# A change to a kernel

A Trainium2 kernel in Tile. Each change is traced through the code before it is run; then its result is given, and at the end why.

## The inputs

From the reference program:

~~~python
D_MODEL = 1024
BATCH = 1
SEQ = 1024
DEPTH = 1
N_MIXERS = 4
QBLOCK = 128
NORM_EPS = 1e-6
NEG_BIG = -1e30
F32 = jnp.float32
DA_HEADS = 8
DA_HEAD_DIM = 64
DA_IN_WIDTH = 3 * DA_HEADS * 2 * DA_HEAD_DIM
NSA_HEADS = 16
NSA_KV_GROUPS = 2
NSA_HEAD_DIM = 64
NSA_QBLOCK = 64
CMP_BLOCK = 32
CMP_STRIDE = 16
CMP_HIDDEN = 256
SEL_BLOCK = 64
N_SELECT = 8
WINDOW = 512
NSA_IN_WIDTH = NSA_HEADS * NSA_HEAD_DIM + 6 * NSA_KV_GROUPS * NSA_HEAD_DIM + 3 * NSA_HEADS
GDN_HEADS = 8
GDN_HEAD_DIM = 128
GDN_CHUNK = 64
GDN_IN_WIDTH = 4 * GDN_HEADS * GDN_HEAD_DIM + 2 * GDN_HEADS
CONV_WIDTH = 4
LRU_WIDTH = D_MODEL
LRU_BLOCKS = 4
LRU_C = 8.0
N_GROUPS = 4
EXPERTS_PER_GROUP = 4
N_EXPERTS = N_GROUPS * EXPERTS_PER_GROUP
TOP_K_IN_GROUP = 2
D_EXPERT = 512
kernel_name = 'hybrid_interleaved_diffattn_nsa_gdn_rglru_hmoe'
~~~

The reference program's inputs, by name, type and shape:

~~~text
x: float32 [1, 1024, 1024]
norm_mix: float32 [1, 1024]
norm_ffn: float32 [1, 1024]
da_w_in: float32 [1, 1024, 3072]
da_q_norm: float32 [1, 64]
da_k_norm: float32 [1, 64]
da_lambda_q1: float32 [1, 64]
da_lambda_k1: float32 [1, 64]
da_lambda_q2: float32 [1, 64]
da_lambda_k2: float32 [1, 64]
da_subln: float32 [1, 128]
da_w_out: float32 [1, 1024, 1024]
nsa_w_in: float32 [0, 1024, 1840]
nsa_q_norm: float32 [0, 64]
nsa_k_norm: float32 [0, 3, 64]
nsa_cmp_pos: float32 [0, 2, 32, 64]
nsa_cmp_w1: float32 [0, 2, 2048, 256]
nsa_cmp_w2: float32 [0, 2, 256, 64]
nsa_w_out: float32 [0, 1024, 1024]
gdn_w_in: float32 [0, 1024, 4112]
gdn_conv_w: float32 [0, 4, 3072]
gdn_a_log: float32 [0, 8]
gdn_dt_bias: float32 [0, 8]
gdn_out_norm: float32 [0, 128]
gdn_w_out: float32 [0, 1024, 1024]
lru_w_in: float32 [0, 1024, 2048]
lru_conv_w: float32 [0, 4, 1024]
lru_conv_b: float32 [0, 1024]
lru_w_a: float32 [0, 4, 256, 256]
lru_b_a: float32 [0, 1024]
lru_w_x: float32 [0, 4, 256, 256]
lru_b_x: float32 [0, 1024]
lru_lambda: float32 [0, 1024]
lru_w_out: float32 [0, 1024, 1024]
moe_w_group: float32 [1, 1024, 4]
moe_b_group: float32 [1, 4]
moe_w_router: float32 [1, 1024, 16]
moe_b_router: float32 [1, 16]
moe_w_gate: float32 [1, 16, 1024, 512]
moe_w_up: float32 [1, 16, 1024, 512]
moe_w_down: float32 [1, 16, 512, 1024]
~~~

## The kernel

This version passes the check below. Parts that the changes do not touch are left out, as marked.

~~~python
from contextlib import ExitStack
import concourse.bass as bass
import concourse.tile as tile
from concourse import mybir
from concourse._compat import with_exitstack
F32 = mybir.dt.float32
F32R = mybir.dt.float32r
BF = mybir.dt.bfloat16
I32 = mybir.dt.int32
AF = mybir.ActivationFunctionType
OP = mybir.AluOpType
AX = mybir.AxisListType
PSUM = bass.MemoryType.PSUM
DRAM = bass.MemoryType.DRAM
T = 1024
D = 1024
H = 8
NT = T // 128
NK = D // 128
LAMBDA_INIT = 0.2
EPS = 1e-6
NE = 16
FE = 512
CAP = 140
REM = CAP - 128
XW = D + NE
RSQRT_MAGIC = 0x5F3759DF
@with_exitstack
def trunk_layer_kernel(ctx, tc, a, out):
    nc = tc.nc
    vec, act, pool, pe, sp = nc.vector, nc.scalar, nc.gpsimd, nc.tensor, nc.sync
    ctx.enter_context(tc.manual_schedule())
    cst = ctx.enter_context(tc.tile_pool(name="cst", bufs=1))
    dram = ctx.enter_context(tc.tile_pool(name="dram", bufs=1, space=DRAM))
    def f(ap):
        return ap.bitcast(F32)
    uid = [0]
    def rsqrt(src, n, pl, tag, eng=None, bufs=2):
        eng = eng or pool
        t = pl.tile([128, 2, n], F32, name="rs_" + tag, bufs=bufs)
        y, u = t[:, 0], t[:, 1]
        eng.tensor_scalar(y.bitcast(I32), src.bitcast(I32), -0.5, float(RSQRT_MAGIC), op0=OP.mult, op1=OP.add)
        for _ in range(3):
            eng.tensor_mul(u, y, y)
            if eng is pool:
                eng.tensor_mul(u, u, src)
                eng.tensor_scalar(u, u, -0.5, 1.5, op0=OP.mult, op1=OP.add)
                eng.tensor_mul(y, y, u)
            else:
# ... lines 50 to 55 stand in the diff
                       base=0, channel_multiplier=-1)
    o_dram = dram.tile([H - 2, 128, T], F32, name="o_dram")
    xn_dram = dram.tile([T, XW], F32, name="xn_dram")
    xin = a["x"].rearrange("b (t p) d -> (b t) p d", p=128)
    w_in = a["da_w_in"].rearrange("o (c p) (s h e) -> p (o c) s h e", p=128, s=3, h=H)
    big = ctx.enter_context(tc.tile_pool(name="big", bufs=1))
    wp = ctx.enter_context(tc.tile_pool(name="wp", bufs=11))
    def big_tile(shape, dt, name, apart=False):
        return big.tile(shape, dt, name=name, tag="b8x" if apart else "b8", bufs=2 if apart else 6)
    def w_tile(shape, dt, name):
        return wp.tile(shape, dt, name=name, tag="w")
    rt = ctx.enter_context(tc.tile_pool(name="rt", bufs=1))
    wr = rt.tile([128, NK, 20], F32, name="wr")
    b20 = rt.tile([128, 20], F32, name="b20")
    gcol = rt.tile([128, NK], F32, name="gcol")
    ramp = rt.tile([128, 4], F32, name="ramp")
# ... lines 72 to 77 stand in the diff
    thr = rt.tile([128, 8], F32, name="thr")
    rank1 = rt.tile([128, NT, NE], F32, name="rank1")
    cnt1 = rt.tile([128, NE], F32, name="cnt1")
    ia = rt.tile([128, NE, 4], F32, name="ia")
    ir = rt.tile([128, 4, 4], F32, name="ir")
    gidx = rt.tile([128, NE + 4], I32, name="gidx")
    sidx = rt.tile([128, NE + 4], I32, name="sidx")
    nround = rt.tile([128, 1], I32, name="nround")
    def routing_constants():
        with nc.allow_non_contiguous_dma(reason="small vectors"):
            sp.dma_start(gcol, a["norm_ffn"].rearrange("o (c p) -> p (o c)", p=128))
            sp.dma_start(wr[:, :, 0:4], a["moe_w_group"].rearrange("o (c p) g -> p (o c) g", p=128))
            sp.dma_start(wr[:, :, 4:20], a["moe_w_router"].rearrange("o (c p) g -> p (o c) g", p=128))
            for n, lo, k in (("moe_b_group", 0, 4), ("moe_b_router", 4, 16)):
                sp.dma_start(b20[:, lo:lo + k], bass.AP(tensor=a[n].tensor, offset=a[n].offset,
                                                          ap=[[0, 128], [1, k]]))
        pool.tensor_mul(wr, wr, gcol[:, :, None].to_broadcast([128, NK, 20]))
# ... lines 95 to 100 stand in the diff
        pool.memset(ones, 1.0)
        pool.affine_select(before, ones, pattern=[[1, 128]], compare_op=OP.is_gt, fill=0.0,
                           base=0, channel_multiplier=-1)
        pool.memset(rmask, 1.0)
        pool.affine_select(rmask, rmask, pattern=[[-REM, 4]], compare_op=OP.is_ge, fill=0.0,
                           base=0, channel_multiplier=1)
        pool.affine_select(rmask, rmask, pattern=[[REM, 4]], compare_op=OP.is_ge, fill=0.0,
                           base=REM - 1, channel_multiplier=-1)
        pool.iota(tokp[:, :, 0], pattern=[[1, NT]], base=0, channel_multiplier=0, **imp)
        pool.iota(tokp[:, :, 1], pattern=[[0, NT]], base=0, channel_multiplier=1, **imp)
        pool.memset(tokp[:, :, 2:4], 1.0)
        pool.memset(cnt1, 1.0)
    order = [4 * j + b for b in range(4) for j in range(4)]
    FIRST, REST = order[:2], (range(1, 4), range(5, NE))
    def index_masks(t):
        pm = w_tile([128, NE * CAP], BF, "pm")
        def main(e):
            vec.tensor_scalar(pm[:, e * 128:e * 128 + 128], slot1[:, :128], rank1[:, t, e:e + 1], None,
                              op0=OP.is_equal)
        def rem():
            vec.tensor_tensor(pm[:, NE * 128:].rearrange("p (b j s) -> p b j s", b=4, j=4),
                              slot1[:, None, None, 128:].to_broadcast([128, 4, 4, REM]),
                              rank1[:, t].rearrange("p (j b) -> p b j", b=4)[:, :, :, None].to_broadcast([128, 4, 4, REM]),
                              op=OP.is_equal)
        return pm, [lambda e=e: main(e) for e in FIRST] + [rem] + [lambda e=e: main(e) for r in REST for e in r]
    def index_add(t, pm, ps_pool, tag, first, part=None, bufs=1):
        ps = ps_pool.tile([128, NE + 4, 4], F32, name="ix", tag=tag, bufs=bufs)
        parts = {None: [range(NE)], 0: [range(e, e + 1) for e in FIRST], 1: REST}[part]
# ... lines 129 to 131 left out
        if part != 1:
            for b in range(4):
                m = NE * 128 + b * 4 * REM
                pe.matmul(ps[:4 * REM, NE + b], lhsT=pm[:, m:m + 4 * REM], rhs=tokp[:, t], start=True, stop=True)
        if first:
            vec.tensor_copy(ia, ps[:, :NE])
            vec.tensor_copy(ir[:4 * REM], ps[:4 * REM, NE:])
            return
        for r in parts:
            es = slice(r[0], r[-1] + 1)
            vec.tensor_add(ia[:, es], ps[:, es], ia[:, es])
        if part != 1:
            vec.tensor_add(ir[:4 * REM], ps[:4 * REM, NE:], ir[:4 * REM])
    def gather_index(lo, hi):
        src, p = (ia[:, lo:hi], 128) if hi <= NE else (ir, 4 * REM)
        u = rt.tile([128, NE], F32, name="ixu", bufs=2)[:p, :hi - lo]
        vec.scalar_tensor_tensor(u, src[:p, :, 0], 128.0, src[:p, :, 1], op0=OP.mult, op1=OP.add)
        vec.tensor_copy(gidx[:p, lo:hi], u)
    def scatter_index():
        for p, lo, n, src in ((128, 0, NE, ia), (4 * REM, NE, 4, ir)):
            u = rt.tile([128, 2, NE], F32, name="ixs", bufs=2)
            tok, d = u[:p, 0, :n], u[:p, 1, :n]
            vec.scalar_tensor_tensor(tok, src[:p, :, 0], 128.0, src[:p, :, 1], op0=OP.mult, op1=OP.add)
            vec.tensor_scalar(d, src[:p, :, 2], dump[:p, 1:2], dump[:p, 0:1], op0=OP.mult, op1=OP.add)
# ... lines 156 to 158 left out
    psS = es_ps.enter_context(tc.tile_pool(name="psS", bufs=2, space=PSUM))
    psQ = es_ps.enter_context(tc.tile_pool(name="psQ", bufs=1, space=PSUM))
    att = es_att.enter_context(tc.tile_pool(name="att", bufs=1))
    bias = att.tile([128, T], F32, name="bias")
    pool.iota(bias, pattern=[[1, T]], base=-(T - 128), channel_multiplier=-1,
              allow_small_or_imprecise_dtypes=True)
    pool.affine_select(bias, bias, pattern=[[-1, T]], compare_op=OP.is_ge, fill=-1e30,
                       base=T - 128, channel_multiplier=1)
# ... lines 167 to 177 left out
    def split_w(h, c):
# ... lines 179 to 184 left out
        act.activation(wh, r, AF.Copy, scale=g)
        vec.scalar_tensor_tensor(wl, r, g, f(wh), op0=OP.mult, op1=OP.subtract)
    xt, RX = {}, {}
    def load_x(t):
        xt[t] = w_tile([128, D], F32, "xraw")
        sp.dma_start(xt[t], xin[t])
    def norm_x(tiles, eng):
        n = len(tiles)
        ss = att.tile([128, 2], F32, name="ssx", bufs=2)[:, :n]
        for i, t in enumerate(tiles):
            sq = att.tile([128, D], F32, name="sqx", tag="pdT", bufs=2)
            act.activation(sq, xt[t], AF.Square, accum_out=ss[:, i:i + 1])
        eng.tensor_scalar(ss, ss, 1.0 / D, EPS, op0=OP.mult, op1=OP.add)
        r = rsqrt(ss, n, att, f"x{n}", eng, 8)
        for i, t in enumerate(tiles):
            RX[t] = r[:, i:i + 1]
    def transpose_x(t):
        x = xt[t]
        hT[t] = big_tile([128, 2, NK, 128], F32R, "hT", t < 2)
        both = []
        if t % 2 and t < 4:
            p8 = psS.tile([128, NK, 128], F32, name="tp8", tag="sc")
        for g in range(2):
            ps = p8[:, 4 * g:4 * g + 4] if t % 2 and t < 4 else psQ.tile([128, 4, 128], F32, name="tp", bufs=2)
# ... lines 209 to 212 left out
        for ps, hh, hl in both:
            act.activation(hh, ps, AF.Copy)
        for ps, hh, hl in both:
            vec.tensor_sub(hl, ps, f(hh))
    gm8 = att.tile([NK, 128], F32, name="gm8")
    sp.dma_start(gm8, a["norm_mix"].rearrange("o (c p) -> (o c) p", p=128))
    gm = att.tile([128, NK], F32, name="gm")
# ... lines 220 to 224 left out
    for al in ALS:
        for c in range(2):
            other = slice(64 * (1 - c), 64 * (2 - c))
            vec.tensor_scalar(al[other, c], ident[other, None, :].to_broadcast([64, 2, 128]), 0.0, None, op0=OP.mult)
    QK, SS = {}, {}
    LEAD = 4
    def qkv(h, t, part):
        if part == 0:
            if h == 0 and t < LEAD and t % 2:
                qkv.ps = psQ.tile([128, 384], F32, name="qkv", tag="po", bufs=1)
            elif (8 * h + t >= LEAD and (t - LEAD) % NT in (0, 2)):
                qkv.ps = psS.tile([128, 384], F32, name="qkv", tag="sc")
            else:
                qkv.ps = psQ.tile([128, 384], F32, name="qkv", tag="qkv", bufs=1)
        ps = qkv.ps
# ... lines 240 to 243 left out
        if part == 1:
            rs = RX[t]
# ... lines 246 to 249 left out
            act.activation(qk.rearrange("p a b -> p (a b)"), ps[:, :256], AF.Copy, scale=rs)
            v = att.tile([128, 2, 128], F32R, name="vHL", bufs=13)
            vb = att.tile([128, 128], BF, name="vb", bufs=13)
            VV[h, t] = v, vb
            act.activation(v[:, 0], ps[:, 256:], AF.Copy, scale=rs)
            vec.scalar_tensor_tensor(v[:, 1], ps[:, 256:], rs, f(v[:, 0]), op0=OP.mult, op1=OP.subtract)
            sq = att.tile([128, 4, 64], F32, name="sqk")
            act.activation(sq.rearrange("p a b -> p (a b)"), qk.rearrange("p a b -> p (a b)"), AF.Square)
            vec.tensor_reduce(SS[h, t // 2][:, t % 2], sq, axis=AX.X, op=OP.add)
            act.activation(vb, f(v[:, 0]), AF.Copy)
    QN = {}
    def qk_norm(h, p):
        ss = SS.pop((h, p)).rearrange("p a b -> p (a b)")
        pool.tensor_scalar(ss, ss, 1.0 / 64, EPS, op0=OP.mult, op1=OP.add)
        rs = rsqrt(ss, 8, att, "qk").rearrange("p (a b) -> p a b", a=2)
# ... lines 265 to 267 left out
        for j in range(2):
            pool.tensor_mul(qn[:, j], qk[:, j], rs[:, j][:, :, None].to_broadcast([128, 4, 64]))
    def qk_transpose(h, p):
# ... lines 271 to 276 left out
        q, k = (psQ.tile([128, 2, 128], F32, name="tp", bufs=2) for _ in range(2))
# ... lines 278 to 283 left out
        half = slice(0, 64), slice(64, 128)
        def kmt(part, c):
            return km[part, c, 2 * p * 128:(2 * p + 2) * 128].rearrange("p (j n) -> p j n", j=2)
        for c, (a, b) in enumerate((half, half[::-1])):
            act.activation(kmt(a, c), k[a], AF.Copy)
        for c, (a, b) in enumerate((half, half[::-1])):
            act.activation(ahp[a, c], q[a], AF.Copy, scale=gq[a, 0:1])
        for c, (a, b) in enumerate((half, half[::-1])):
            vec.tensor_sub(kmt(b, c), k[a], f(kmt(a, c)))
        for c, (a, b) in enumerate((half, half[::-1])):
            vec.scalar_tensor_tensor(alp[a, c], q[a], gq[a, 0:1], f(ahp[a, c]), op0=OP.mult, op1=OP.subtract)
            act.activation(ahp[b, c], f(ahp[a, c]), AF.Copy)
    S, SC, PDT, OU, SM = {}, {}, {}, {}, {}
    def scores(h, t):
# ... lines 298 to 302 left out
        if h not in SM:
            SM[h] = att.tile([128, NT, 4], F32, name="sm", bufs=2)
        sm = SM[h][:, t]
        nm = att.tile([128, 2], F32, name="nm", bufs=2)
        tiles = []
        for c in range(2):
            if n == 2 or c == 0:
                p2 = psS.tile([128, 2, 512], F32, name="sc")
            ps = p2 if n == 2 else p2[:, c:c + 1]
            tiles.append(ps)
            for k in range(n):
                ks = slice(k * wc, (k + 1) * wc)
# ... lines 315 to 317 left out
    def biased(h, t, c):
        st, sm, nm, tiles, n, wc, w = SC[h, t]
        sv = st[c][:, :w].rearrange("p (n w) -> p n w", n=n)
        bv = bias[:, T - w:].rearrange("p (n w) -> p n w", n=n)
        vec.tensor_tensor_reduce(sv, tiles[c][:, :n, :wc], bv, -1.0, 3e38, OP.add, OP.min, nm[:, c:c + 1])
    def expo(h, t, c):
        st, sm, nm, tiles, n, wc, w = SC[h, t]
        act.activation(st[c][:, :w], st[c][:, :w], AF.Exp, scale=-1.0, bias=nm[:, c:c + 1],
                       accum_out=sm[:, c:c + 1])
    def combine(h, t):
        st, sm, nm, tiles, n, wc, w = SC.pop((h, t))
        vec.reciprocal(sm[:, 2:3], sm[:, 1:2])
        vec.scalar_tensor_tensor(sm[:, 3:4], sm[:, 0:1], nlam, sm[:, 2:3], op0=OP.mult, op1=OP.mult)
        vec.scalar_tensor_tensor(st[0][:, :w], st[1][:, :w], sm[:, 3:4], st[0][:, :w],
                                 op0=OP.mult, op1=OP.add)
    def pd_transpose(h, t):
        st = S.pop((h, t))
        ph = att.tile([128, NT, 128], F32R, name="pdH", tag="pdT", bufs=2)
        pl = att.tile([128, NT, 128], BF, name="pdL", bufs=2)
        PDT[h, t] = ph, pl
        for g in range(0, t + 1, 4):
            n = min(4, t + 1 - g)
            ps = psQ.tile([128, 4, 128], F32, name="tp", tag="po" if t < 4 else "tp", bufs=1 if t < 4 else 2)
            for k in range(n):
                pe.transpose(ps[:, k], st[:, (g + k) * 128:(g + k + 1) * 128], ident)
            act.activation(ph[:, g:g + n], ps[:, :n], AF.Copy)
            vec.tensor_sub(pl[:, g:g + n], ps[:, :n], f(ph[:, g:g + n]))
    def pv(h, t):
        if h not in OU:
            OU[h] = {}, att.tile([128, NT], F32, name="sso", bufs=2)
# ... lines 348 to 351 left out
        ps = psQ.tile([128, 2, 128], F32, name="po", bufs=1)
# ... lines 353 to 364 left out
        vec.tensor_reduce(o, ps.rearrange("p a b -> p b a"), axis=AX.X, op=OP.add)
# ... lines 366 to 368 left out
    def o_norm(h):
        ou, sso = OU[h]
        sm = SM.pop(h)
        e = att.tile([128, 2, NT], F32, name="epso")
        pool.tensor_mul(e[:, 0], sm[:, :, 0], sm[:, :, 0])
        pool.tensor_scalar(e[:, 0], e[:, 0], EPS, None, op0=OP.mult)
        pool.tensor_scalar(e[:, 1], sso, 1.0 / 128, None, op0=OP.mult)
        pool.tensor_add(e[:, 0], e[:, 0], e[:, 1])
        r = rsqrt(e[:, 0], NT, att, "o")
        for g in range(2):
            pool.tensor_mul(ou[g], ou[g], r[:, 4 * g:4 * g + 4, None].to_broadcast([128, 4, 128]))
    def o_transpose(h):
        ou, sso = OU.pop(h)
        oT = att.tile([128, T], F32, name="oT")
        for g in range(2):
            ps = psQ.tile([128, 4, 128], F32, name="tp", bufs=2)
            for k in range(4):
                pe.transpose(ps[:, k], ou[g][:, k], ident)
            act.activation(oT[:, 512 * g:512 * g + 512], ps.rearrange("p a b -> p (a b)"), AF.Copy,
                           scale=sub08)
# ... lines 389 to 391 left out
    wo, ot, xr, ORAW = {}, {}, {}, {}
    w_out = a["da_w_out"].rearrange("o (c p) d -> p (o c) d", p=128)
    o_view = o_dram.rearrange("h e t -> e h t")
    def load_gain():
        R["gain"] = w_tile([128, D], F32, "gffn")
        g = a["norm_ffn"]
        sp.dma_start(R["gain"], bass.AP(tensor=g.tensor, offset=g.offset, ap=[[0, 128], [1, D]]))
# ... lines 399 to 402 left out
    def split_wout(k):
        wo[k] = big_tile([128, 2, 2, 512], F32R, "wo", k < 2)
        r = wo.pop(("r", k))
        act.activation(wo[k][:, 0], r, AF.Copy)
        (pool if k == NK - 1 else vec).tensor_sub(wo[k][:, 1], r, f(wo[k][:, 0]))
# ... lines 408 to 410 left out
    def load_res(t):
        xr[t] = w_tile([128, D], F32, "xres")
        sp.dma_start(xr[t], xin[t])
    def prep_o(t):
# ... lines 415 to 417 left out
        for dst, src in ((slice(0, H - 2), r), (slice(H - 2, H - 1), ON[H - 2][:, None, t * 128:(t + 1) * 128])):
            act.activation(oh[:, dst], src, AF.Copy)
            vec.tensor_sub(ol[:, dst], src, f(oh[:, dst]))
        ot[t] = oh, ol
    def o_norm1(t):
# ... lines 423 to 426 left out
        pool.tensor_scalar(e[:, 0:1], e[:, 0:1], EPS, None, op0=OP.mult)
        pool.tensor_scalar(e[:, 1:2], sso[:, t:t + 1], 1.0 / 128, None, op0=OP.mult)
        pool.tensor_add(e[:, 0:1], e[:, 0:1], e[:, 1:2])
        r = rsqrt(e[:, 0:1], 1, att, "o1")
        o = ou[t // 4][:, t % 4]
        pool.tensor_scalar(o, o, r, None, op0=OP.mult)
    def o_transpose1(t):
        ou, sso = OU[H - 1]
        oh, ol = ot[t]
        ps = psQ.tile([128, 4, 128], F32, name="tp", bufs=2)
        pe.transpose(ps[:, 0], ou[t // 4][:, t % 4], ident)
        act.activation(oh[:, H - 1], ps[:, 0], AF.Copy, scale=sub08)
        vec.scalar_tensor_tensor(ol[:, H - 1], ps[:, 0], sub08, f(oh[:, H - 1]),
                                 op0=OP.mult, op1=OP.subtract)
    def out_proj(t, half, c0=0, c1=NK):
        if c0 == 0:
            if t < 4 or half == 0:
                out_proj.ps = psQ.tile([128, 512], F32, name="op", tag="qkv", bufs=1)
            else:
                out_proj.ps = psS.tile([128, 512], F32, name="op", tag="sc")
        ps = out_proj.ps
        oh, ol = ot[t]
        hs = slice(512 * half, 512 * half + 512)
        for c in range(c0, c1):
            for o, w in ((oh, 0), (oh, 1), (ol, 0)):
                pe.matmul(ps, lhsT=o[:, c], rhs=wo[4 * half + c // 2][:, w, c % 2],
                          start=(c == 0 and o is oh and w == 0), stop=(c == NK - 1 and o is ol))
        if c1 == NK:
            vec.tensor_add(xr[t][:, hs], ps, xr[t][:, hs])
    R = {}
    def square(t, half=None):
        if t not in R:
            R[t] = w_tile([128, XW], F32, "xn"), rt.tile([128, 2], F32, name="ss2", bufs=2)
        xn, ss = R[t]
        cs, k = (slice(0, D), 0) if half is None else (slice(512 * half, 512 * half + 512), half)
        junk = xn[:, cs] if half is None else R["T", t][0][:, 4:].rearrange("p a b -> p (a b)")
        act.activation(junk, xr[t][:, cs], AF.Square, accum_out=ss[:, k:k + 1])
    def residual(t):
        ot.pop(t)
        x2 = xr[t]
        sp.dma_start(out[t * 128:(t + 1) * 128], x2)
        if t == 0:
            sp.dma_start(out[T:], x2)
        square(t)
# ... lines 471 to 479 stand in the diff
                xT = att.tile([128, NK, 128], F32, name="x2T", tag="pdT", bufs=2)
            else:
                xT = w_tile([128, NK, 128], F32, "x2T")
            R["T", t] = xT, psS.tile([128, NK, 128], F32, name="tp8", tag="sc")
        xT, ps = R["T", t]
        for k in range(4 * halves[0], 4 * halves[-1] + 4):
            pe.transpose(ps[:, k], xr[t][:, k * 128:(k + 1) * 128], ident)
        for g in halves:
            act.activation(xT[:, 4 * g:4 * g + 4], ps[:, 4 * g:4 * g + 4], AF.Copy)
    def logits(t, c0=0, c1=NK):
        if c0 == 0:
            R["l", t] = psQ.tile([128, 32], F32, name="lg", tag="tp", bufs=2)
        for c in range(c0, c1):
            pe.matmul(R["l", t][:, :20], lhsT=R["T", t][0][:, c], rhs=wr[:, c], start=(c == 0), stop=(c == NK - 1))
    fill = []
    class Interleaved:
        def __getattr__(self, name):
            def call(*args, **kw):
                r = getattr(nc.vector, name)(*args, **kw)
                if fill:
                    fill.pop(0)()
                return r
            return call
    def flush():
        while fill:
            fill.pop(0)()
    def route(t):
        if t >= 0:
            logits(t)
# ... lines 509 to 577 stand in the diff
        pe.matmul(ps[:, :16], lhsT=before, rhs=sv, start=True, stop=True)
        pe.matmul(ps[:, 16:], lhsT=ones, rhs=sv, start=True, stop=True)
        r = rt.tile([128, NE], F32, name="rk1", bufs=2)
        vec.tensor_add(r, ps[:, :16], cnt1)
        vec.tensor_mul(rank1[:, t], r, sv)
        vec.tensor_add(cnt1, ps[:, 16:], cnt1)
        R["pm", t], todo = index_masks(t)
        fill.extend(todo)
    def route_i(t, part=None, tag="po"):
        index_add(t, R["pm", t], psQ, tag, t == 0, part, 2 if tag == "tp" else 1)
    def load_params():
        load_params.lqk = lqk = w_tile([128, 4, 64], F32, "lqk")
        with nc.allow_non_contiguous_dma(reason="small vectors"):
            for i, n in enumerate(("da_lambda_q1", "da_lambda_k1", "da_lambda_q2", "da_lambda_k2")):
                sp.dma_start(lqk[:, i], bass.AP(tensor=a[n].tensor, offset=a[n].offset, ap=[[0, 128], [1, 64]]))
            for i, n in enumerate(("da_q_norm", "da_k_norm")):
                for s in range(2):
                    sp.dma_start(gq[64 * s:64 * s + 64, i:i + 1], a[n].rearrange("o d -> d o"))
            sp.dma_start(sub08, a["da_subln"].rearrange("o d -> d o"))
    def lambda_and_gains():
        ld = att.tile([128, 2], F32, name="ld")
        lqk = load_params.lqk
        lj = w_tile([128, 64], F32, "lj")
        for i in range(2):
            vec.tensor_tensor_reduce(lj, lqk[:, 2 * i], lqk[:, 2 * i + 1], 1.0, 0.0, OP.mult, OP.add, ld[:, i:i + 1])
        act.activation(ld, ld, AF.Exp)
        vec.scalar_tensor_tensor(nlam, ld[:, 1:2], -LAMBDA_INIT, ld[:, 0:1], op0=OP.add, op1=OP.subtract)
        vec.scalar_tensor_tensor(gq[:, 0:1], gq[:, 0:1], 0.125, gq[:, 1:2], op0=OP.mult, op1=OP.mult)
        vec.tensor_scalar(sub08, sub08, 1.0 - LAMBDA_INIT, None, op0=OP.mult)
# ... lines 607 to 612 left out
    ps = psQ.tile([128, 4, 128], F32, name="tp", bufs=2)
    for _ in range(8):
        pe.matmul(ps[:, 1], lhsT=ident, rhs=ident, start=True, stop=True)
    pe.transpose(ps[:, 0, :NK], gm8, ident[:NK, :NK])
    vec.tensor_copy(gm, ps[:, 0, :NK])
    transpose_x(0)
    for c in range(NK):
        split_w(0, c)
    norm_x([0, 1], pool)
    def on(f_, g, *args):
        if 0 <= g < NT * H:
            f_(g // NT, g % NT, *args)
    def on1(f_, t, *args):
        if 0 <= t < NT:
            f_(t, *args)
    E0, LATE = NT * H - LEAD, 5
    def more_tokens(q):
        if q + 2 < NT:
# ... lines 631 to 633 left out
            if q + 5 < NT:
                load_x(q + 5)
    def crossings(g, h, t):
        if g % 2 and 0 <= g + 1 < NT * H:
            qk_transpose((g + 1) // NT, (g + 1) % NT // 2)
        if t == 4 and 0 < h < H - 1:
            o_transpose(h - 1)
    for g in range(-LEAD, E0 + LATE):
        h, t = divmod(g, NT)
        q = g + LEAD
        e = g - E0
        if t == 0 and 0 <= h < H:
            vec.tensor_scalar(bias, bias, 0.5, None, op0=OP.mult)
# ... lines 647 to 654 left out
        on(qkv, q, 0)
# ... lines 656 to 669 left out
        if 0 < e + NT < NT - 1:
            c = e + NT - 1
            split_wout(c)
            if c + 4 < NK:
# ... lines 674 to 692 left out
        on(qkv, q, 1)
# ... lines 694 to 696 left out
        if q % 2 and q < NT * H:
            qk_norm(q // NT, q % NT // 2)
# ... lines 699 to 713 left out
        if g == E0 - NT - 1:
            load_gain()
            for c in range(4):
                load_wout(c)
        if e == -1:
            for c in (NK - 2, NK - 1):
                split_wout(c)
            o_transpose1(0)
            load_o(1)
            load_res(0)
        on1(o_norm1, g - 1 - NT * (H - 1))
    def late(e):
        out_proj(e, 0, 0, 4)
        route_x(e - 1)
        route_i(e - 3, None, "tp")
        route_r(e - 2)
        flush()
        if e == LATE:
            prep_o(e + 1)
            o_transpose1(e + 1)
            load_o(e + 2)
        if e + 1 < NT:
            load_res(e + 1)
        out_proj(e, 0, 4, NK)
        route(e - 1)
        out_proj(e, 1)
# ... lines 740 to 745 stand in the diff
        route_r(t - 2)
        flush()
        out_proj(t, 0, 4, NK)
        start(0)
        route(t - 1)
        start(1)
        out_proj(t, 1, 0, 4)
# ... lines 753 to 763 stand in the diff
        route_x(t, (1,))
        logits(t, 4)
# ... lines 766 to 781 stand in the diff
            fill.pop(0)()
        route_i(t, 0)
        for e in FIRST:
# ... lines 785 to 797 stand in the diff
                gather_index(r[0], r[-1] + 1)
            scatter_index()
        es_ps.close()
        return other_experts
    late(LATE)
    prep_o(LATE + 2)
    o_transpose1(LATE + 2)
    es_att.close()
    wg = a["moe_w_gate"].rearrange("o e (p c) f -> p (o e) c f", p=128)
    wu = a["moe_w_up"].rearrange("o e (p c) f -> p (o e) c f", p=128)
    wd = a["moe_w_down"].rearrange("o e (c p) d -> p (o e) c d", p=128)
    def moe_round(index):
        with ExitStack() as es:
            mo = es.enter_context(tc.tile_pool(name="mo", bufs=1))
            tiles = [(0, 0), (0, 1)]
            for n in range(NE - 1):
                tiles += [(n, 2), (n, 3), (n + 1, 0), (n + 1, 1), (n, 4), (n, 5)]
            tiles[-2:-2] = [(NE - 1, 2), (NE - 1, 3)]
            tiles += [(NE - 1, 4), (NE - 1, 5)]
            LA, NR = 4, 8
            raw, full, WH, WL, X, Y, HX, XR, YR = {}, {}, {}, {}, {}, {}, {}, {}, {}
            def load(g, queue=sp):
                if g >= len(tiles):
                    return
                n, k = tiles[g]
                e = order[n]
                src = wd[:, e, :, 512 * (k - 4):512 * (k - 4) + 512] if k >= 4 else \
                    (wg, wu)[k // 2][:, e, 4 * (k % 2):4 * (k % 2) + 4]
                if g == NR - 1:
                    raw[g] = [w_tile([128, 2, 512], F32, "raw") for _ in range(2)]
                    for i, r in enumerate(raw[g]):
                        sp.dma_start(r, src[:, 2 * i:2 * i + 2])
                    return
                if (g - (g >= NR)) % (NR - 1) < 5:
                    r = mo.tile([128, 4, 512], F32, name="raw", bufs=5)
                else:
                    r = big_tile([128, 4, 512], F32, "raw", True)
                queue.dma_start(r, src)
                raw[g] = r[:, :2], r[:, 2:]
                full[g] = r
            def split_h(g):
                if g < len(tiles):
                    WH[g] = big_tile([128, 4, 512], F32R, "mH")
                    if g in full:
                        act.activation(WH[g], full[g], AF.Copy)
                        return
                    for i, r in enumerate(raw[g]):
                        act.activation(WH[g][:, 2 * i:2 * i + 2], r, AF.Copy)
            def split_l(g):
                if g < len(tiles):
                    WL[g] = mo.tile([128, 4, 512], BF, name="mL", bufs=4)
                    if g in full:
                        vec.tensor_sub(WL[g], full[g], f(WH[g]))
                        return
                    for i, r in enumerate(raw[g]):
                        vec.tensor_sub(WL[g][:, 2 * i:2 * i + 2], r, f(WH[g])[:, 2 * i:2 * i + 2])
            def gather(n):
                e = order[n]
                x = w_tile([128, XW], F32, "xg")
                pool.indirect_dma_start(out=x, out_offset=None, in_=xn_dram[:, :],
                                        in_offset=bass.IndirectOffsetOnAxis(ap=gidx[:, e:e + 1], axis=0))
                X["g", n] = x
            def gather_rem(b):
                x = w_tile([128, XW], F32, "xgr")
                pool.indirect_dma_start(out=x[:4 * REM], out_offset=None, in_=xn_dram[:, :],
                                        in_offset=bass.IndirectOffsetOnAxis(ap=gidx[:4 * REM, NE + b:NE + b + 1], axis=0))
                X["gr", b] = x
            def xpose_rem(b):
                x = X["gr", b]
                if b == 0:
                    p = ps.tile([128, NK, 4 * REM], F32, name="tp0", tag="gu", bufs=3)
                else:
                    p = ps.tile([128, NK, 4 * REM], F32, name="tp", bufs=2)
                for c in range(NK):
                    pe.transpose(p[:, c], x[:4 * REM, c * 128:(c + 1) * 128], ident[:4 * REM, :4 * REM])
                xr = mo.tile([128, NK, 4 * REM], F32, name="xr")
                act.activation(xr, p, AF.Copy)
                cr = mo.tile([128, 5], F32, name="cr", bufs=2)
                vec.tensor_tensor_reduce(cr[:4 * REM, :4], x[:4 * REM, D + b::4], rmask[:4 * REM], 1.0, 0.0,
                                         OP.mult, OP.add, cr[:4 * REM, 4:5])
                XR[b] = xr, cr
            def xpose(n):
                x = X["g", n]
                xT = mo.tile([128, NK, 2, CAP], F32R, name="xT", bufs=2)
                xb = mo.tile([128, NK, CAP], BF, name="xb", bufs=2)
# ... lines 883 to 888 left out
                def main():
                    for g in range(2):
                        gs = slice(4 * g, 4 * g + 4)
                        act.activation(xT[:, gs, 0, :128], tp[g], AF.Copy)
                        vec.tensor_sub(xT[:, gs, 1, :128], tp[g], f(xT[:, gs, 0, :128]))
                def rem():
                    b, j = divmod(n, 4)
                    r = XR[b][0][:, :, REM * j:REM * j + REM]
                    act.activation(xT[:, :, 0, 128:], r, AF.Copy)
                    vec.tensor_sub(xT[:, :, 1, 128:], r, f(xT[:, :, 0, 128:]))
                    vec.tensor_copy(xb, f(xT[:, :, 0]))
                    X["T", n] = xT, xb
# ... lines 901 to 922 left out
            def results():
                return [ps.tile([128, 2, 512], F32, name="gu", bufs=3) for _ in range(2)]
# ... lines 925 to 927 left out
            def prepare(g):
# ... lines 929 to 934 left out
                while done_l[0] <= g + lead:
                    split_l(done_l[0])
                    load(done_l[0] + NR)
# ... lines 938 to 948 left out
            def gate(n, behind=None):
                def silu():
                    GT[n] = []
                    for p in sums(res):
                        gt = mo.tile([128, 2, CAP], F32, name="gt", bufs=2)
                        vec.tensor_reduce(gt, p, axis=AX.X, op=OP.add)
                        act.activation(gt, gt, AF.Silu)
                        GT[n].append(gt)
                xT, xb = X["T", n]
                res = results()
                half(res, xT, xb, 0, NK, behind)
                half(res, xT, xb, 4, NK, silu)
            def up(n, first, second):
                def hidden():
                    if b:
                        b()
                    HX[n] = hx, hb = w_tile([128, 4, 2, CAP], F32R, "hx"), mo.tile([128, 4, CAP], BF, name="hb", bufs=2)
                    for i, p in enumerate(sums(res)):
                        ut = mo.tile([128, 2, CAP], F32, name="ut", bufs=2)
                        qs = slice(2 * i, 2 * i + 2)
                        vec.tensor_reduce(ut, p, axis=AX.X, op=OP.add)
                        vec.tensor_mul(ut, GT[n][i], ut)
                        act.activation(hx[:, qs, 0], ut, AF.Copy)
                        act.activation(hb[:, qs], f(hx[:, qs, 0]), AF.Copy)
                        vec.tensor_sub(hx[:, qs, 1], ut, f(hx[:, qs, 0]))
                xT, xb = X["T", n]
                res = results()
                a_ = first() if first else ()
                half(res, xT, xb, 0, NK, lambda: [do() for do in a_])
                b = second() if second else None
                half(res, xT, xb, 4, NK, hidden)
            def down(n, q, first=None):
                def out_():
                    if a_:
                        a_()
                    for i, p in enumerate(sums(res)):
                        yl = mo.tile([128, 2, CAP], F32, name="yl", tag="ut", bufs=2)
                        act.activation(yl, p[:, :, :, 1], AF.Copy)
                        vec.tensor_add(Y[n][:, 4 * q + 2 * i:4 * q + 2 * i + 2], p[:, :, :, 0], yl)
                if q == 0:
                    Y[n] = w_tile([128, NK, CAP], F32, "yT")
# ... lines 990 to 992 left out
            def finish(n):
                b, j = divmod(n, 4)
                y = Y.pop(n)
                if j == 0:
                    YR[b] = mo.tile([128, NK, 4, REM], F32, name="yr", bufs=2)
                act.activation(YR[b][:, :, j], y[:, :, 128:], AF.Copy)
                return add(lambda c: y[:, c, :128], 128, order[n], X["g", n][:, D + order[n]:D + order[n] + 1])
            def finish_rem(b):
                yr = YR.pop(b)
                return add(lambda c: yr[:, c].rearrange("p a b -> p (a b)"), 4 * REM, NE + b, XR[b][1][:4 * REM, 4:5])
            def add(part, m, col, cw):
# ... lines 1004 to 1008 left out
                def rest():
                    yo = w_tile([128, D], F32, "yo")
                    for g in range(2):
                        act.activation(yo[:m, 512 * g:512 * g + 512], tp[g][:m].rearrange("p a b -> p (a b)"), AF.Copy,
                                       scale=cw)
                    pool.indirect_dma_start(out=out[:, :], out_offset=bass.IndirectOffsetOnAxis(ap=sidx[:m, col:col + 1], axis=0),
                                            in_=yo[:m], in_offset=None, compute_op=OP.add)
                return rest
            def start(part):
                if part == 0:
                    split_h(0)
                    for g in range(5, NR):
                        load(g)
                elif part == 1:
                    pass
                elif part == 2:
                    split_l(0)
                elif part == 3:
                    split_h(1)
                elif part == 4:
                    load(0 + NR)
                elif part == 5:
                    for g in range(2, 5):
                        split_h(g)
                else:
                    gather(0)
                    gather_rem(0)
                    gather(1)
# ... lines 1037 to 1043 stand in the diff
            load(1 + NR, act)
            xpose_rem(0)
            warm = ps.tile([128, 128], F32, name="warm", tag="gu", bufs=3)
# ... lines 1047 to 1052 stand in the diff
            def after(n):
                if n in (5, 9, NE - 2):
                    finish_rem((n - 1) // 4 - 1)()
                if n % 4 == 2 and n + 2 < NE:
                    xpose_rem(n // 4 + 1)
            gate(0, lambda: rest(ps) if rest else None)
            for n in range(NE - 1):
                if n + 2 < NE:
                    gather(n + 2)
                    if n % 4 == 1 and n + 3 < NE:
                        gather_rem((n + 3) // 4)
                up(n, lambda: xpose(n + 1), (lambda: finish(n - 1)) if n else None)
                gate(n + 1)
                if n == NE - 2:
                    up(NE - 1, None, None)
                down(n, 0)
                after(n)
                down(n, 1)
            n = NE - 1
            down(n, 0, lambda: finish(n - 1))
            down(n, 1)
            finish(n)()
            finish_rem(n // 4)()
    def general_rounds():
        mx = rt.tile([128, 10], F32, name="mx")
        vec.tensor_reduce(mx[:, 0:1], cnt1, axis=AX.X, op=OP.max)
        vec.tensor_scalar(mx[:, 1:9], thr, 1.0, mx[:, 0:1], op0=OP.add, op1=OP.is_lt)
        vec.tensor_reduce(mx[:, 9:10], mx[:, 1:9], axis=AX.X, op=OP.add)
        vec.tensor_copy(nround, mx[:, 9:10])
        n = nc.values_load(nround[0:1, 0:1], min_val=0, max_val=8)
        with tc.For_i(0, n):
            vec.tensor_scalar(rank1, rank1, -float(CAP), None, op0=OP.add)
            moe_round(next_index)
    def next_index(start):
        with tc.tile_pool(name="psi", bufs=1, space=PSUM) as psi:
            for t in range(NT):
# ... lines 1089 to 1092 left out
        gather_index(0, NE)
        gather_index(NE, NE + 4)
# ... lines 1095 to 1097 left out
    def first_index(start):
        for e in range(LATE + 1, NT - 1):
# ... lines 1100 to 1106 left out
def kernel(**inputs):
# ... lines 1108 to 1116 left out
    out = nc.dram_tensor("out_0_dram", (T + 128, D), F32, kind="ExternalOutput").ap()
# ... lines 1118 to 1120 left out
    return r.results[0]["out_0_dram"][:T].reshape(1, T, D)
~~~

## The check

Each version is built for the chip and then run in the instruction-level simulator with its race detector on. The run must end, and the outputs must be finite and agree with the reference within bounds. A version can fail by a data race, a semaphore race, a deadlock, NaN or inf, wrong values, a read of memory that it has not written, or a refusal by the build. The simulator fills memory that was never written with NaN and refuses most reads of bytes that still belong to an earlier tile. Tile gives a tile its slot at its first write; tiles of one tag take their slots in the order in which the code first writes them, while other ready work may be reordered; a deadlock over slots is found when the kernel is built.

## Change 1, to the kernel above

~~~diff
--- before.py
+++ after.py
@@ -50,6 +50,15 @@
                 eng.scalar_tensor_tensor(u, u, -0.5, src, op0=OP.mult, op1=OP.mult)
                 eng.scalar_tensor_tensor(y, u, 1.5, y, op0=OP.add, op1=OP.mult)
         return y
+    def rsqrt_half(h):
+        t = rt.tile([128, 2], F32, name="rs_h")
+        y, u = t[:, 0:1], t[:, 1:2]
+        vec.tensor_scalar(y.bitcast(I32), h.bitcast(I32), -0.5, float(RSQRT_MAGIC - (1 << 22) - (1 << 30)),
+                          op0=OP.mult, op1=OP.add)
+        for _ in range(3):
+            vec.scalar_tensor_tensor(u, y, h, y, op0=OP.mult, op1=OP.mult)
+            vec.scalar_tensor_tensor(y, u, 1.5, y, op0=OP.add, op1=OP.mult)
+        return y
     ident = cst.tile([128, 128], F32, name="ident")
     pool.memset(ident, 0.0)
     pool.affine_select(ident, ident, pattern=[[1, 128]], compare_op=OP.not_equal, fill=1.0,
@@ -72,6 +81,7 @@
     before = rt.tile([128, 128], BF, name="before")
     ones = rt.tile([128, 128], BF, name="ones")
     slot1 = rt.tile([128, CAP], BF, name="slot1")
+    iota16 = rt.tile([128, NE], F32, name="iota16")
     tokp = rt.tile([128, NT, 4], BF, name="tokp")
     dump = rt.tile([128, 2], F32, name="dump")
     rmask = rt.tile([128, 4], F32, name="rmask")
@@ -95,6 +105,7 @@
         imp = dict(allow_small_or_imprecise_dtypes=True)
         pool.iota(ramp, pattern=[[-1, 4]], base=4, channel_multiplier=0, **imp)
         pool.iota(thr, pattern=[[CAP, 8]], base=CAP, channel_multiplier=0, **imp)
+        pool.iota(iota16, pattern=[[1, NE]], base=0, channel_multiplier=0, **imp)
         pool.iota(slot1, pattern=[[1, CAP]], base=1, channel_multiplier=0, **imp)
         pool.iota(dump[:, 0:1], pattern=[[0, 1]], base=T, channel_multiplier=1, **imp)
         pool.iota(dump[:, 1:2], pattern=[[0, 1]], base=-T, channel_multiplier=-1, **imp)
@@ -471,9 +482,13 @@
         xn, ss = R[t]
         pool.tensor_scalar(ss[:, 0:1], ss[:, 0:1], 1.0 / D, EPS, op0=OP.mult, op1=OP.add)
         R[t] = xn, rsqrt(ss[:, 0:1], 1, rt, "x2")
-    def times_gain(t, x, q):
-        pool.tensor_mul(R[t][0][:, :D].rearrange("p (c q) -> p c q", q=128)[:, :, q], x[:, :, q],
-                        R["gain"].rearrange("p (q c) -> p c q", c=NK)[:, :, q])
+    def times_gain(t, x, q, scale=None):
+        dst = R[t][0][:, :D].rearrange("p (c q) -> p q c", q=128)[:, q]
+        src, gain = (y.rearrange("p (q c) -> p q c", c=NK)[:, q] for y in (x, R["gain"]))
+        if scale is None:
+            vec.tensor_mul(dst, src, gain)
+        else:
+            vec.scalar_tensor_tensor(dst, src, scale, gain, op0=OP.mult, op1=OP.mult)
     def route_x(t, halves=(0, 1)):
         if 0 in halves:
             if t < 5:
@@ -509,69 +524,54 @@
             route_b(t)
         flush()
     iv = Interleaved()
-    def first_of(eq, name):
+    def others_of(eq, name):
         w = rt.tile([128, 5], F32, name=name, bufs=2)
         iv.tensor_tensor_reduce(w[:, :4], eq, ramp, 1.0, 0.0, OP.mult, OP.max, w[:, 4:5])
-        iv.tensor_scalar(w[:, :4], w[:, :4], w[:, 4:5], None, op0=OP.is_equal)
+        iv.tensor_scalar(w[:, :4], w[:, :4], w[:, 4:5], -1e30, op0=OP.not_equal, op1=OP.mult)
         return w[:, :4]
-    def route_b(t, between=None):
+    def route_b(t):
         xn, rs = R[t]
         x2, ps = xr.pop(t), R.pop(("l", t))
         R.pop(("T", t))
         lg = rt.tile([128, 20], F32, name="lg", bufs=2)
         iv.scalar_tensor_tensor(lg, ps[:, :20], rs, b20, op0=OP.mult, op1=OP.add)
-        if t < NT - 1:
-            act.activation(xn[:, :D].rearrange("p (c q) -> p q c", q=128), x2.rearrange("p (q c) -> p q c", c=NK),
-                           AF.Copy, scale=rs)
-            times_gain(t, xn[:, :D].rearrange("p (c q) -> p c q", q=128), slice(0, 128))
-        else:
+        if t == NT - 1:
             act.activation(xn[:, :D], xn[:, :D], AF.Copy, scale=rs)
             sp.dma_start(xn_dram[t * 128:(t + 1) * 128, :D], xn[:, :D])
-            between()
-        l16 = lg[:, 4:].rearrange("p (g e) -> p g e", g=4)
         s = rt.tile([128, 8], F32, name="rs", bufs=2)
         e4 = rt.tile([128, 4], F32, name="e4", bufs=2)
         eq = rt.tile([128, 4], F32, name="eq", bufs=2)
-        m = rt.tile([128, 4, 4], F32, name="mx4", bufs=2)
-        k = rt.tile([128, 4, 4, 4], F32, name="k16", bufs=2)
-        o1, o2, l2, c = (k[:, i] for i in range(4))
-        sel = rt.tile([128, 4, 4], BF, name="sel", bufs=2)
-        rampb = ramp[:, None, :].to_broadcast([128, 4, 4])
-        def wide(x):
-            return x[:, :, None].to_broadcast([128, 4, 4])
+        lm = rt.tile([128, 4, 4], F32, name="lm", bufs=2)
+        m8 = rt.tile([128, 8], F32, name="m8", bufs=2)
+        i8 = rt.tile([128, 8], mybir.dt.uint32, name="i8", bufs=2)
+        i2 = rt.tile([128, 2], F32, name="i2", bufs=2)
+        k = rt.tile([128, 2, NE], F32, name="k16", bufs=2)
+        o1, c2 = k[:, 0], k[:, 1]
+        sel = rt.tile([128, NE], BF, name="sel", bufs=2)
         iv.tensor_reduce(s[:, 0:1], lg[:, :4], axis=AX.X, op=OP.max, negate=True)
-        iv.tensor_reduce(m[:, 0], l16, axis=AX.X, op=OP.max)
         act.activation(e4, lg[:, :4], AF.Exp, bias=s[:, 0:1], accum_out=s[:, 1:2])
         iv.tensor_scalar(eq, lg[:, :4], s[:, 0:1], 0.0, op0=OP.add, op1=OP.is_equal)
-        iv.tensor_tensor(o1, l16, wide(m[:, 0]), op=OP.is_equal)
-        og = first_of(eq, "og")
-        iv.tensor_mul(o1, o1, rampb)
-        iv.tensor_reduce(m[:, 1], o1, axis=AX.X, op=OP.max)
-        iv.tensor_tensor(o1, o1, wide(m[:, 1]), op=OP.is_equal)
-        iv.scalar_tensor_tensor(l2, o1, -1e30, l16, op0=OP.mult, op1=OP.add)
-        iv.tensor_reduce(m[:, 2], l2, axis=AX.X, op=OP.max)
-        iv.tensor_tensor(o2, l2, wide(m[:, 2]), op=OP.is_equal)
-        iv.tensor_sub(m[:, 3], m[:, 2], m[:, 0])
-        iv.tensor_mul(o2, o2, rampb)
-        iv.tensor_tensor_reduce(e4, og, m[:, 3], 1.0, 0.0, OP.mult, OP.add, s[:, 3:4])
-        iv.tensor_reduce(m[:, 1], o2, axis=AX.X, op=OP.max)
-        act.activation(s[:, 4:5], s[:, 3:4], AF.Exp)
-        iv.reciprocal(s[:, 2:3], s[:, 1:2])
-        iv.tensor_tensor(o2, o2, wide(m[:, 1]), op=OP.is_equal)
-        iv.tensor_scalar(s[:, 5:6], s[:, 4:5], 1.0, None, op0=OP.add)
-        iv.tensor_add(c, o1, o2)
+        out_g = others_of(eq, "og")
+        iv.tensor_tensor(lm, lg[:, 4:].rearrange("p (g e) -> p g e", g=4),
+                         out_g[:, :, None].to_broadcast([128, 4, 4]), op=OP.add)
+        lm = lm.rearrange("p g e -> p (g e)")
+        iv.max(m8, lm)
+        iv.max_index(i8, m8, lm)
+        act.activation(s[:, 4:5], m8[:, 0:1], AF.Exp, scale=-1.0, bias=m8[:, 1:2])
+        iv.tensor_copy(i2, i8[:, :2])
+        iv.tensor_scalar(o1, iota16, i2[:, 0:1], None, op0=OP.is_equal)
+        iv.scalar_tensor_tensor(sel, iota16, i2[:, 1:2], o1, op0=OP.is_equal, op1=OP.add)
+        iv.scalar_tensor_tensor(s[:, 5:6], s[:, 4:5], 1.0, s[:, 1:2], op0=OP.add, op1=OP.mult)
         iv.reciprocal(s[:, 5:6], s[:, 5:6])
-        iv.tensor_mul(sel, c, wide(og))
-        iv.tensor_mul(s[:, 5:6], s[:, 5:6], s[:, 2:3])
         iv.tensor_mul(s[:, 6:7], s[:, 5:6], s[:, 4:5])
-        iv.tensor_scalar(c, o1, s[:, 5:6], None, op0=OP.mult)
-        iv.scalar_tensor_tensor(c, o2, s[:, 6:7], c, op0=OP.mult, op1=OP.add)
-        iv.tensor_mul(xn[:, D:].rearrange("p (g e) -> p g e", g=4), c, wide(og))
+        iv.tensor_scalar(c2, iota16, i2[:, 1:2], s[:, 6:7], op0=OP.is_equal, op1=OP.mult)
+        iv.scalar_tensor_tensor(xn[:, D:], o1, s[:, 5:6], c2, op0=OP.mult, op1=OP.add)
         if t < NT - 1:
+            times_gain(t, x2, slice(0, 128), rs)
             sp.dma_start(xn_dram[t * 128:(t + 1) * 128], xn)
         else:
             sp.dma_start(xn_dram[t * 128:(t + 1) * 128, D:], xn[:, D:])
-        R[t] = sel.rearrange("p g e -> p (g e)")
+        R[t] = sel
     def route_r(t):
         sv = R.pop(t)
         ps = psQ.tile([128, 32], F32, name="rk", tag="tp", bufs=2)
@@ -740,6 +740,10 @@
         residual(e)
     def last(start):
         t = NT - 1
+        def warm_up(n):
+            warm = psQ.tile([128, 512], F32, name="warm", tag="qkv", bufs=1)
+            for _ in range(n):
+                pe.matmul(warm, lhsT=before, rhs=ones[:, None, :].to_broadcast([128, 4, 128]), start=True, stop=True)
         out_proj(t, 0, 0, 4)
         route_x(t - 1)
         route_i(t - 3)
@@ -753,11 +757,10 @@
         route_x(t, (0,))
         square(t, 0)
         xn, ss = R[t]
-        pool.tensor_scalar(ss[:, 0:1], ss[:, 0:1], 1.0 / D, EPS, op0=OP.mult, op1=OP.add)
-        x2 = xr[t].rearrange("p (q c) -> p c q", c=NK)
+        pool.tensor_scalar(ss[:, 0:1], ss[:, 0:1], -0.5 / D, -0.5 * EPS, op0=OP.mult, op1=OP.add)
+        x2 = xr[t]
         times_gain(t, x2, slice(0, 64))
         route_i(t - 2)
-        start(2)
         out_proj(t, 1, 4, NK)
         square(t, 1)
         logits(t, 0, 4)
@@ -766,16 +769,17 @@
         ot.pop(t)
         x_sum = xr[t]
         times_gain(t, x2, slice(64, 128))
-        vec.scalar_tensor_tensor(ss[:, 1:2], ss[:, 1:2], 1.0 / D, ss[:, 0:1], op0=OP.mult, op1=OP.add)
-        R[t] = xn, rsqrt(ss[:, 1:2], 1, rt, "x2", vec)
+        vec.scalar_tensor_tensor(ss[:, 1:2], ss[:, 1:2], -0.5 / D, ss[:, 0:1], op0=OP.mult, op1=OP.add)
+        R[t] = xn, rsqrt_half(ss[:, 1:2])
         start(3)
         route_r(t - 1)
         rest = fill[3:]
         del fill[3:]
-        route_b(t, lambda: start(4))
+        route_b(t)
         sp.dma_start(out[t * 128:(t + 1) * 128], x_sum)
         start(5)
         flush()
+        warm_up(14)
         route_i(t - 1, 0)
         route_r(t)
         for _ in range(3):
@@ -785,13 +789,14 @@
             gather_index(e, e + 1)
         gather_index(NE, NE + 4)
         start(6)
-        warm = psS.tile([128, 512], F32, name="warm", tag="sc")
-        for _ in range(9):
-            pe.matmul(warm, lhsT=before, rhs=ones[:, None, :].to_broadcast([128, 4, 128]), start=True, stop=True)
+        start(2)
+        start(4)
+        warm_up(12)
         for do in rest:
             do()
         route_i(t - 1, 1)
         flush()
+        warm_up(8)
         def other_experts(ps_pool):
             index_add(t, R["pm", t], ps_pool, "gu", False, 1, 3)
             for r in REST:
@@ -1037,7 +1042,6 @@
             for g in range(5):
                 load(g)
             rest = index(start)
-            split_l(1)
             ps = es.enter_context(tc.tile_pool(name="psm", bufs=1, space=PSUM))
             main, rem = xpose(0)
             main()
@@ -1047,6 +1051,7 @@
             for _ in range(12):
                 pe.matmul(warm, lhsT=before, rhs=ones, start=True, stop=True)
             rem()
+            split_l(1)
             for g in (2, 3):
                 split_l(g)
                 load(g + NR)
~~~

### Trace

1. The diff, hunk by hunk.
- `rsqrt_half` is new: tile `rs_h` in `rt`, all on VectorE.
- `iota16` is new: [128,16] F32 in `rt`, written by `pool.iota`.
- `times_gain` moves from GpSimd to VectorE, with q-major views and an optional scale.
- `first_of` becomes `others_of`. `route_b` is rebuilt on `iv.max` and `iv.max_index`, with tiles `lm`, `m8`, `i8`, `i2` and a smaller `k16`, and a bf16 `sel` of [128,16].
- `last` gains `warm_up` (psQ tag `qkv`). Its sums are scaled by -0.5, `start(2)` and `start(4)` come after `start(6)`, and the psS `warm` goes.
- In `moe_round`, `split_l(1)` moves from just after `index(start)` to just after `rem()`.

2. Does the magic constant in `rsqrt_half` fit a negative input? The input is h = -x/2. Read as int32, its bits are I(x) - 2^23 - 2^31. Times -0.5 this gives -I(x)/2 + 2^22 + 2^30. Adding `RSQRT_MAGIC - (1 << 22) - (1 << 30)` leaves MAGIC - I(x)/2, the usual seed. The Newton step makes u = y*h*y = -x*y*y/2, then y = (u + 1.5)*y, which is right. In `last`, ss0 becomes -0.5*s0/D - 0.5*EPS and ss1 becomes -0.5*s1/D + ss0, so h is -0.5*(mean + EPS). The rounding of an fp32 ALU near 2^30 is about 64 units in the seed, which three steps remove.

3. Does `times_gain` keep its index map? Before, xn[c*128+q] = x[q*8+c]*gain[q*8+c]. Now `dst` views "(c q) -> p q c", and both sources view "(q c) -> p q c", so element (q,c) goes to the same place. For t < 7 the factor `rs` enters as the scalar. For t = 7 ACT still applies `scale=rs` in place afterwards. `x2` is raw `xr[t]` in both calls. The map holds.

4. Who writes the new names before they are read? `iota16` is written among the routing constants, beside `ramp`. `m8` is written in full by `iv.max` and read by `max_index` and by the Exp. `i8` is written by `max_index`, and `i2` by the copy of `i8[:, :2]`. `k16` halves `o1` and `c2` are both written before the final combination. All of these are SBUF operands on VectorE or ACT, apart from the GpSimd iota into SBUF.

5. Is the routing arithmetic the same? `others_of` gives 0 for the first best group and -1e30 for the others, so `lm` keeps four live logits. The top two of sixteen are then the top two of that group. The Exp computes exp(m1 - m0) through `scale=-1.0` and bias `m8[:, 1:2]`. The first weight is 1/((1+x)*sum), the second is that times x. `sel` is the sum of two one-hots at different indices, 0 or 1, exact in bf16. Finite values near -1e30 never reach an exponent. No fault here.

6. Does `warm_up` collide in PSUM? A [128,512] F32 tile is one bank, tag `qkv`, bufs 1. The previous user is `out_proj(t, 0, ...)`, whose `vec.tensor_add` at c1 == NK reads it before the first `warm_up(14)`. Half 1 for t = 7 takes psS tag `sc`. The later `warm_up` tiles follow one another on TensorE, each matmul with `start=True`, and nothing reads them. Closed by those tags.

7. Does the later `start(4)` starve the `raw` slots? In `load`, g = 0..4 gives `(g - (g >= NR)) % 7` = 0..4, all `mo` tag `raw`, bufs 5. g = 5 and 6 go to `b8x`, and g = 7 goes to two `w` tiles. g = 8 gives 7 % 7 = 0, again `mo` `raw`, so it needs the slot of raw 0. The readers of raw 0 are `split_h(0)` in `start(0)` and `split_l(0)` in `start(2)`. The new order writes `start(2)` and then `start(4)`, so the slot frees before load 8. This one closes.

8. Does load 9 find a slot? In `moe_round` the order is now: loads 0 to 4; `rest = index(start)`; `main()`; `load(1 + NR, act)`; `xpose_rem(0)`; the warm matmuls; `rem()`; `split_l(1)`. For g = 9 the expression is (9 - 1) % 7 = 1 < 5, hence `mo` `raw` again. At that point the five slots hold raw 8, 1, 2, 3 and 4. A slot frees after the last reader of its tile:
- raw 1: `split_l(1)`, written after `rem()`;
- raw 2 and raw 3: `split_l(g)` in `for g in (2, 3)`, later still;
- raw 4: `split_l(4)`, which no printed line issues before this point; `start` has only `split_l(0)`, and `prepare` belongs to the gate, up and down halves;
- raw 8: loaded last, its splits are later.
Before the change `split_l(1)` stood ahead of `load(1 + NR, act)` and freed raw 1. Now all five are occupied when load 9 is reached.

9. Can `split_l(1)` run anyway while load 9 waits? The load is issued on the ACT queue. The Trainium skill's DMA page says a semaphore wait of a DMA happens on the issuing sequencer before dispatch, so ACT's later instructions stay behind it. Those include `act.activation(xr, p, AF.Copy)` in `xpose_rem` and, in `rem()`, `act.activation(xT[:, :, 0, 128:], r, AF.Copy)`. On VectorE, `rem()` has `vec.tensor_sub(xT[:, :, 1, 128:], r, f(xT[:, :, 0, 128:]))`, which reads both of those results. `split_l(1)` is `vec.tensor_sub(WL[g], full[g], f(WH[g]))`, behind that subtraction on VectorE, and the Trainium skill's PSUM page gives the ScalarE and VectorE queues as strict FIFO.

10. The cycle is load 9 (ACT) -> slot of raw 1 -> `split_l(1)` (VectorE) -> `rem()` subtraction (VectorE) -> `rem()` activation (ACT) -> behind load 9. `tc.manual_schedule()` is entered at the top, so the written order is what each engine follows; no reordering breaks the ring. Could the omitted lines of `first_index` free raw 1? They can only call `start(part)`, and its parts are printed: none calls `split_l(1)`. The same order recurs in `general_rounds` through `next_index`.

11. Weighing. The routing rewrite, the half-scaled square root, the gain layout and the warm-up banks trace clean. The moved `split_l(1)` leaves load 9 without any of five `raw` slots while its only early release sits behind work that needs ACT. This does not depend on timing, and a slot deadlock is found at build time, ahead of any numeric result. The forecast is a deadlock over the `raw` tag.

Verdict before the run: it deadlocks (chance of passing: 5 in 100).

### Result

The version deadlocked.

~~~text
DeadlockException: Deadlock detected!
Tile raw_8747 (needed by I-8748, InstDMACopy from kernel.py::840) is waiting for a slot of tag 'raw' (without tag= or offset=, a tile's tag is its name) of pool 'mo' (bufs=5); all of that tag's slots are held by raw_8133, raw_8135, raw_8137, raw_8139, raw_8657.
If the tiles on a line above must be live at the same time, raise bufs= for their tag or give some of them another tag.
  line 1123, in kernel: with tile.TileContext(nc) as tc:
~~~

## Trying a fix

Steps 8 to 10 found this: raw_8747 is load 9, raw_8133 to raw_8139 are raw 1 to 4, and raw_8657 is raw 8. Here `load(1 + NR, act)` is put after `split_l(1)`; moving the load keeps the change's late `split_l(1)`.

~~~diff
--- before.py
+++ after.py
@@ -1046,5 +1046,4 @@
             main, rem = xpose(0)
             main()
-            load(1 + NR, act)
             xpose_rem(0)
             warm = ps.tile([128, 128], F32, name="warm", tag="gu", bufs=3)
@@ -1053,4 +1052,5 @@
             rem()
             split_l(1)
+            load(1 + NR, act)
             for g in (2, 3):
                 split_l(g)
~~~

The activations of `xpose_rem(0)` and `rem()` now precede load 9 on ACT, so VectorE can reach `split_l(1)` and free raw 1. Loads 10 and 11 still follow `split_l(2)` and `split_l(3)`, and the four `mL` slots suffice for WL 0 to 3. No tile is added. The remaining risk is a numeric fault or race in the routing rewrite that the build-time deadlock hid; the trace makes that unlikely. Chance of passing: 88 in 100.

The patched version passed the check.

The pass confirms that load 9 finds its slot once it follows `split_l(1)`; the patched version was not run on a chip. The patch cures the fault and keeps the late `split_l(1)`. It gives up issuing load 9 ahead of `xpose_rem(0)`, the warm matmuls and `rem()`. By the same trace, putting `split_l(1)` back just before that load should also serve, but it was not run and takes back that line of the change.

## Why change 1 failed

A tile waits until a slot of its tag is free, as the message itself says, and a slot is free only after the last use of its tile, which for the `raw` tiles is their last reader. For at least one of the tiles that hold the slots, that reader must not stand behind the first write of the new tile, whether through data or through the order of an engine's queue. The earlier kernel was protected by `split_l(1)` standing before `load(1 + NR, act)`.

On a chip. The build stops while the instructions are being ordered, so no program exists and nothing reaches a chip.

The trace in hindsight. Steps 8 to 10 decided it, and they hold. Step 10 rests on a reading of `tc.manual_schedule()` that no printed line spells out, and on left-out lines of `first_index`; the result supports both for this path. Its remark on `general_rounds` was not tested separately, since the message names a single waiting tile.

The first build stopped before it could settle any numeric result of steps 2 to 6. The patched version keeps the routing, square-root, gain and warm-up code and meets the check, which bears those steps out as far as the check reaches.

To carry over. When the last reader of a slot's tile is moved later, or a load that needs the slot is moved earlier, list the tiles holding that tag's slots at that load. Then check, where `tc.manual_schedule()` keeps the written order, that the last reader of at least one of them does not depend, through data, engine order or a wait for another slot, on that load or on work which follows it on its issuing engine.
